# A change to a kernel

A Trainium2 kernel in raw Bass. Each change is traced through the code before it is run; then its result is given, and at the end why.

## The inputs

From the reference program:

~~~python
D_MODEL = 1024
BATCH = 1
SEQ = 512
DEPTH = 1
PLE_DIM = 256
N_HEADS = 8
HEAD_DIM = 64
N_KV_HEADS = 2
HEADS_PER_GROUP = N_HEADS // N_KV_HEADS
L_CMP = 32
D_STRIDE = 16
CMP_HIDDEN = 256
L_SLC = 64
N_SEL = 16
WINDOW = 512
Q_BLOCK = 128
N_BUCKETS = 32
MAX_EXACT = N_BUCKETS // 2
MAX_DISTANCE = 128
D_CONV = D_MODEL // 2
CONV_WIDTH = 31
D_FF = 2816
FFN_CONV_WIDTH = 3
EPS = 1e-6
NEG = -1e30
FORCE = 1e4
N_CONV_IN = 2 * D_CONV
N_Q = N_HEADS * HEAD_DIM
N_KV = 6 * N_KV_HEADS * HEAD_DIM
N_NSA_GATE = 3 * N_HEADS
N_MERGE = 2 * D_MODEL
N_IN = N_CONV_IN + N_Q + N_KV + N_NSA_GATE + N_MERGE
_first_inputs = first_inputs
_narrow_inputs = first_inputs
DEPTH_2 = 2
N_MIXERS = 2
N_HYENA = (DEPTH_2 + 1) // 2
N_RWKV = DEPTH_2 // 2
RMS_EPS = 1e-6
HY_ORDER = 2
HY_N_PROJ = HY_ORDER + 1
HY_SHORT_CONV = 3
HY_EMB = 33
HY_BANDS = (HY_EMB - 1) // 2
HY_FILTER_WIDTH = 64
HY_DECAY_TARGET = 1e-2
HY_FAST_DECAY_PCT = 0.3
HY_SLOW_DECAY_PCT = 1.5
RW_HEAD = 64
RW_DECAY_LORA = 64
def setup_inputs(seed=0):
    out = dict(first_inputs(seed))
    for name, value in second_inputs(seed + 1).items():
        if name != "x":
            out[name + "_2"] = value
    for name, value in third_inputs(seed + 2).items():
        if name != "x":
            out[name + "_3"] = value
    return out
def setup_inputs(seed=0):
    import zlib
    import numpy as np
    out = dict(_drawn_inputs(seed))
    spreads = {}
    factors = {}
    for name, (base, spread) in spreads.items():
        noise = np.random.default_rng([zlib.crc32(name.encode()), seed]).standard_normal(out[name].shape)
        drawn = base * np.exp(spread * noise) if base else spread * noise
        out[name] = jnp.asarray(drawn.astype(out[name].dtype))
    for name, factor in factors.items():
        out[name] = (out[name] * factor).astype(out[name].dtype)
    return out
~~~

## The kernel

This version passes the check below. Parts that the changes do not touch are left out, as marked.

~~~python
from contextlib import ExitStack
import numpy as np
import concourse.bass as bass
from concourse import mybir
ALU = mybir.AluOpType
ACT = mybir.ActivationFunctionType
F32 = mybir.dt.float32
F32R = mybir.dt.float32r
U32 = mybir.dt.uint32
AX = mybir.AxisListType.X
P = 128
SEQ = 512
D = 1024
KT = D // P
JT = SEQ // P
# ... lines 16 to 25 left out
        self.eng, self.sem, self.base, self.n = eng, sem, 0, 0
# ... lines 27 to 50 left out
        self.nc, self.aps, self.layout, self.ctx = nc, aps, layout, ctx
        self.weights = aps["weights"]
        self.total = self.weights.shape[0]
        self.first = 0
        self.cleared = []
        sb = self.sb
        self.ring = sb("weight_ring", [P, SLOTS, CHUNK])
# ... lines 58 to 66 left out
        at = self.layout["columns"][name][0]
        return self.cols[:, bass.ds(i + at, n)] if not isinstance(i, int) else self.cols[:, at + i:at + i + n]
    def con(self, name):
        at, n = self.layout["constants"][name]
# ... lines 71 to 77 left out
    def feed(self, sp, count, used, per=1, base=0):
# ... lines 79 to 91 left out
def stage(G, name, ctx, *semaphores):
    S = {s: G.nc.alloc_semaphore(f"{name}_{s}") for s in semaphores}
    def retire():
        for sem in G.cleared:
            G.nc.release_semaphore(sem)
        G.cleared = list(S.values())
        for sem in G.cleared:
            G.nc.gpsimd.sem_clear(sem)
    ctx.callback(retire)
    return S
# ... lines 102 to 122 left out
def project(pe, G, p, m, bank, rhs, k_tiles=KT, first_wait=None):
# ... lines 124 to 139 left out
def feed_forward(G, name, gain, taps, act_func, shift=0, keep=1.0):
# ... lines 141 to 145 left out
    with ExitStack() as ctx:
        S = stage(G, name, ctx, *RMS, "h_high", "h_split", "rounded", "split", "gate_val", "gate_free", "value_free", "centre", "tap",
                  "activated", "hidden", "tile_high", "tile_split", "down_used", "down_done", "added")
# ... lines 149 to 155 left out
        of = G.x if gain is None else G.hT
# ... lines 157 to 168 left out
        def _(pool):
            def low(p, i, h, up):
# ... lines 171 to 213 left out
        def _(act):
            def high(p, i, h, up):
# ... lines 216 to 315 left out
        at = 0
# ... lines 317 to 356 left out
TAPS = 31
# ... lines 358 to 400 left out
def front(G, T):
# ... lines 402 to 408 left out
    with ExitStack() as ctx:
        S = stage(G, "front", ctx, *RMS, "x_0", "x_1", "x_2", "x_3", "constants", "columns", "onehot", "looked_up", "rows_done", "stored",
                  "h_high", "h_split", "rounded", "split_by_pool", "split_by_dve", "split_ahead", "tile_done", "gate_done", "glu_done", "evacuated", "padded", "tap_done",
                  "gates_sum", "gates_done", "w2_copied", "hidden_sum", "hidden_bias", "hidden_done", "kv_sum", "kv_done",
                  "mg_sum", "mg_done", "conv_sum", "conv_mean", "centred", "conv_squared", "squares_sum", "var_done", "conv_root",
                  "conv_rstd", "scaled", "silu_done", "out_done", "mixed")
# ... lines 415 to 478 left out
        def _(pe):
# ... lines 480 to 489 left out
            def unit(n, bank, ready=None):
# ... lines 491 to 585 left out
        def _(act):
# ... lines 587 to 590 left out
            def high(n):
# ... lines 592 to 601 left out
            for n in range(18):
# ... lines 603 to 615 left out
                elif 12 <= n < 16:
                    m = n - 12
                    for odd in range(2):
                        of_rows = slice(64 * odd, 64 * odd + 64)
                        of = bass.AP(tensor=G.banks[of_rows, 4 + m, odd:odd + 1].tensor, offset=G.banks[of_rows, 4 + m, odd:odd + 1].offset,
# ... lines 621 to 676 left out
        def _(dve):
# ... lines 678 to 688 left out
            done = Link(dve, S["tap_done"])
# ... lines 690 to 692 left out
            def convolve(first, last):
                for n in range(first, last):
                    both, tap, t = n // (2 * TAPS), n % (2 * TAPS) // 2, n // (2 * TAPS) * 2 + n % 2
                    of, w = T.apad[:, t, tap:tap + SEQ], G.col("conv_w", t * TAPS + tap)
# ... lines 697 to 747 left out
def attention(G, T):
# ... lines 749 to 756 left out
    with ExitStack() as ctx:
        S = stage(G, "attn", ctx, "staged", "scored", "lowest", "expd", "turned", "copied", "weighed",
                  "inverted", "coefficient", "combined", "rounded", "split", "mg_sum", "mg_done")
# ... lines 760 to 833 left out
        def _(act):
            def high(f):
# ... lines 836 to 909 left out
        S = stage(G, "mix", ctx, "turned", "copied", "opened", "attn_done", "gated", "mixed", "mixed_high", "mixed_split",
                  "rounded", "split", "out_done", "added")
# ... lines 912 to 984 left out
def layer_embedding(G):
    nc = G.nc
    with ExitStack() as ctx:
        S = stage(G, "ple", ctx, *RMS, "p_loaded", "gate_sum", "gate_done", "embedded", "gated", "added")
# ... lines 989 to 993 left out
        def _(sp):
            sp.dma_start(pT[:, :, :], G.aps["pT"].rearrange("(k p) n -> p k n", p=P)).then_inc(S["p_loaded"], 16)
# ... lines 996 to 1032 left out
        S = stage(G, name, ctx, *RMS)
# ... lines 1034 to 1046 left out
def first_block(G):
    with ExitStack() as ctx:
        T = Shared()
        T.spread = G.nc.alloc_semaphore("bias_spread")
        T.W = G.sb("bias_tiles", [P, HEADS, BIAS_W], ctx=ctx)
        T.qT = G.sb("qT", [P, PER_GROUP, SEQ], ctx=ctx)
        T.kcol = G.sb("compress_columns", [P, 2, L_CMP // 2, GROUPS, N_CMP + 1], ctx=ctx)
        T.ksw = G.sb("keys_T", [P, 2, SEQ], ctx=ctx)
        T.vtok = G.sb("values", [P, JT, 256], ctx=ctx)
        T.gates = G.sb("branch_gates", [P, JT, 3 * HEADS], ctx=ctx)
        T.kcT = G.sb("compressed_keys_T", [P, N_CMP], ctx=ctx)
        T.vc = G.sb("compressed_values", [P, GROUPS * DH], ctx=ctx)
        T.h_parts = [G.sb("first_in_" + part, [P, KT, SEQ], F32R, ctx=ctx) for part in ("high", "low")]
        T.w_parts = [G.sb("first_weights_" + part, [P, 2, UNIT], F32R, ctx=ctx) for part in ("high", "low")]
# ... lines 1061 to 1064 left out
        T.o = G.sb("attn_out", [P, JT, SEQ], ctx=ctx)
        T.mgB = G.sb("merge_gates", [P, KT, SEQ], ctx=ctx)
# ... lines 1067 to 1105 left out
def lay_second(L, a):
    tile = lambda at, t: at + t * P + np.arange(P)
    wide = lambda v: np.concatenate([v, np.zeros((P - v.shape[0], v.shape[1]), np.float32)]) if v.shape[0] < P else v
# ... lines 1109 to 1141 left out
def hyena_filters(G, T):
    nc = G.nc
    with ExitStack() as ctx:
        S = stage(G, "filt", ctx, "decay_loaded", "layer_sum", "step", "sine_in", "sine_done", "filter_sum", "scaled", "added",
                  "spectra", "even_copied", "joined")
# ... lines 1147 to 1158 left out
        def _(sp):
            sp.dma_start(decay[:, :, :], G.aps["decay"].rearrange("(j p) n -> p j n", p=P)).then_inc(S["decay_loaded"], 16)
# ... lines 1161 to 1248 left out
def hyena_projection(G, T):
    nc = G.nc
    U_CHUNKS, X_CHUNKS = 4, 2
    with ExitStack() as ctx:
        S = stage(G, "hyin", ctx, *RMS, "edges", "tile_sum", "biased", "centre", "left", "right", "product", "h_high", "h_split", "rounded", "split")
# ... lines 1254 to 1288 left out
        def _(act):
            act.sem_inc(S["biased"], 8)
            def high(n):
# ... lines 1292 to 1310 left out
        def _(dve):
# ... lines 1312 to 1328 left out
            def u_chunk(p, i):
                for m in range(4):
                    n = 8 * i + 4 * p + m
                    convolve(p, i, m, n, c[:, m, :])
                    if m % 2:
                        dve.wait_ge(S["right"], 8 + n + 1)
                        dve.tensor_tensor(T.uT[:, 4 * i + 2 * p + m // 2, :], c[:, m - 1, :], c[:, m, :], ALU.mult)\
                           .then_inc(S["product"], 1)
                        dve.wait_ge(S["product"], 4 * i + 2 * p + m // 2 + 1)
# ... lines 1338 to 1342 left out
def hyena_convolution(G, T):
    nc = G.nc
    with ExitStack() as ctx:
        S = stage(G, "long", ctx, "turned", "copied", "spectra", "even_copied", "step", "joined", "product",
                  "back", "skipped", "gated", "out_done", "added")
# ... lines 1348 to 1362 left out
        def _(pe):
            for t in range(KT):
                of = parity(T.uT[:, t, :])
# ... lines 1366 to 1376 left out
            for m in range(KT):
                if m % 4 == 0:
                    pe.wait_ge(S["joined"], 8 if m else 6)
                    pe.wait_ge(S["product"], 8 if m else 4)
# ... lines 1381 to 1404 left out
        def _(dve):
            step = Link(dve, S["step"])
            def multiply(n):
# ... lines 1408 to 1421 left out
                for side, op in enumerate((ALU.add, ALU.subtract)):
                    step.mark(dve.tensor_tensor(k[:, 0, side, :], rr[:, 0, :], rr[:, 1, :], op))
                    ins = dve.tensor_tensor(k[:, 1, side, :], ri[:, 0, :], ri[:, 1, :], op)
                    ins.then_inc(S["product"], 1)
# ... lines 1426 to 1445 left out
        T = Shared()
        T.spectrum = G.sb("filter_spectrum", [P, 2, 2, 2, D], ctx=ctx)
        T.uT = G.sb("hyena_u_T", [P, KT, SEQ], ctx=ctx)
        T.x0T = G.sb("hyena_x0_T", [P, KT, SEQ], ctx=ctx)
# ... lines 1450 to 1452 left out
RW_CHUNK = 64
RW_N = 64
N_CHUNKS = SEQ // RW_CHUNK
LEVELS, FIRST_LEVEL = 6, 3
SUB = 1 << FIRST_LEVEL
LORA, GATE_LORA = 64, 128
RW_GN_EPS = RW_N * 1e-5
DECAY_SCALE = -float(np.exp(-0.5))
FWD, BWD = 0, 1
SPILLED = 7
def scan_masks():
    s, t = np.arange(P)[:, None], np.arange(P)[None]
    same = (s // RW_CHUNK) == (t // RW_CHUNK)
    out = []
    for l in range(FIRST_LEVEL, LEVELS):
        b = 1 << l
        m = ((s // (2 * b)) == (t // (2 * b))) & (s % (2 * b) >= b) & (t % (2 * b) < b)
        out += [m, m.T]
# ... lines 1471 to 1481 stand in the diff
    L.row_chunks(a["rw_w_k"][0])
    L.chunk(L.matrix(a["rw_w1"][0, 0]), L.matrix(a["rw_w1"][0, 1]), L.matrix(a["rw_a1"][0]), L.matrix(a["rw_g1"][0]), a["rw_g2"][0])
    L.chunk(wide(a["rw_w2"][0, 0]), wide(a["rw_w2"][0, 1]), np.roll(wide(a["rw_a2"][0]), LORA, 0))
# ... lines 1485 to 1493 left out
    same = np.arange(P)[:, None] // RW_N == np.arange(P)[None] // RW_N
    L.constant("mean64", same.astype(np.float32) / RW_N)
def spread(ap, n):
    return bass.AP(tensor=ap.tensor, offset=ap.offset, ap=[ap.ap[0], [0, n], ap.ap[1]])
def rwkv_projection(G, T):
# ... lines 1499 to 1506 left out
    RING, LRING, LBANKS = 4, 4, 6
# ... lines 1508 to 1510 left out
    with ExitStack() as ctx:
        S = stage(G, "rwin", ctx, *RMS, "neighbours", "edges", "delta", "lerped", "x_high", "x_low", "w_high", "w_low", "used", "summed_up",
                  "evacuated", "lora_in", "lora_used", "out_sum", "out_done", "g2_copied", "select", "raw", "keys_squared", "head_sum",
                  "floored", "rooted", "inverted", "norm_spread", "unit", "share", "mixed", "gained", "x_spilled", "unit_out",
                  "mixed_out", "gained_out", "v_out", *(f"staged_out_{m}" for m in range(KT)))
        sb = lambda name, shape, dt=F32: G.sb("rwin_" + name, shape, dt, ctx=ctx)
        xx, keys, kk, b = (sb(n, [P, KT, SEQ]) for n in ("xx", "k", "kk", "a"))
        staged = sb("staged", [P, KT, SEQ])
        x_parts = [sb("x_" + part, [P, RING, SEQ], F32R) for part in ("high", "low")]
        w_parts = [sb("weights_" + part, [P, 2, UNIT], F32R) for part in ("high", "low")]
# ... lines 1521 to 1528 left out
        xx_squares = lambda m: staged[:, m, :]
# ... lines 1530 to 1532 left out
        lora_at = {W0: (0, LORA), W1: (KT * LORA, LORA), A1: (2 * KT * LORA, LORA), G1: (3 * KT * LORA, GATE_LORA)}
        landed = lambda s: G.ring[:, G.slot(chunk_of(s)), s % 4 * UNIT:(s % 4 + 1) * UNIT]
        arrived = lambda eng, c: G.arrived(eng, c % 2, c // 2)
        @block.sync
# ... lines 1537 to 1542 stand in the diff
            for c in range(2):
                G.feed(sp, 1, S["w_low"], base=4 * c + 3)
                G.first += 1
            sp.wait_ge(S["g2_copied"], 1)
            G.feed(sp, 1, S["out_sum"], base=G1)
            G.first += 1
            sp.dma_start(heads_out, G.aps["head_select"][0:2 * KT, KT * 2 * KT:].rearrange("p (n t) -> p n t", n=2)).then_inc(S["select"], 16)
            for n in range(2 * KT):
                sp.wait_ge(S["out_done"], DECAY + n + 1)
                spill(n // 2, 5 + n % 2, staged[:, n % KT, :], f"staged_out_{n % KT}")
            G.feed(sp, 1, S["out_sum"], base=N_OUT - 1)
            G.first += 1
            for m in range(KT):
                sp.wait_ge(S["unit"], m + 1)
                spill(m, 2, kk[:, m, :], "unit_out")
# ... lines 1558 to 1560 left out
            for n, m in enumerate((*range(1, KT), 0)):
                sp.wait_ge(S["mixed"], n + 1)
                spill(m, 1, keys[:, m, :], "mixed_out")
            for m in range(KT):
                sp.wait_ge(S["evacuated"], KT + m + 1)
                spill(m, 0, staged[:, m, :], f"staged_out_{m}")
# ... lines 1567 to 1583 stand in the diff
            rms_pe(pe, G, S, xx, 7)
            def projection(q):
                for k in range(KT):
                    s = q * KT + k
# ... lines 1588 to 1590 left out
                    for m in range(KT):
                        if k == 0 and q == 2:
                            pe.wait_ge(S["evacuated"], KT + m + 1)
# ... lines 1594 to 1600 left out
            pe.wait_ge(S["evacuated"], KT)
            arrived(pe, LORA_CHUNK)
            w = G.ring[:, G.slot(LORA_CHUNK), :]
            for l, outs in enumerate(((A1,), (W0, W1), (G1,))):
                for k in range(KT):
                    pe.wait_ge(S["lora_in"], l * KT + k + 1)
                    for o in outs:
                        at, width = lora_at[o]
                        low = LORA if o == A1 else 0
# ... lines 1610 to 1623 left out
            for n in range(A2, N_OUT):
# ... lines 1625 to 1633 left out
                if n >= DECAY + KT:
                    m = n - DECAY - KT
                    pe.wait_ge(S["inverted"], 1)
                    if m >= 2:
                        pe.wait_ge(S["unit"], m - 1)
                    pe.matmul(G.banks[:, 6 + m % 2, :], spread_out(m), inverse, start=True, stop=True).then_inc(S["norm_spread"], 1)
            pe.wait_ge(S["out_done"], N_OUT)
            pe.wait_ge(S["unit"], KT)
# ... lines 1642 to 1644 left out
        def _(act):
# ... lines 1646 to 1668 left out
            for m in range(KT):
                act.wait_ge(S["summed_up"], m + 1)
                act.activation(keys[:, m, :], G.banks[:, m, :], ACT.Copy).then_inc(S["evacuated"], 1)
# ... lines 1672 to 1685 left out
            for n in range(A2, N_OUT):
                act.wait_ge(S["out_sum"], n + 1)
                of = G.banks[:, n % LBANKS, :]
# ... lines 1689 to 1704 left out
            for s in range(KT + 1, STEPS):
# ... lines 1706 to 1708 left out
                if s % KT == 0:
                    q = s // KT - 1
                    for m in range(KT):
                        act.wait_ge(S["summed_up"], q * KT + m + 1)
                        act.wait_ge(S[f"staged_out_{m}"], 16 * 2)
                        act.activation(staged[:, m, :], G.banks[:, m, :], ACT.Copy).then_inc(S["evacuated"], 1)
                        if m == 1:
                            w_high(s + 1)
            for m in range(KT):
                act.wait_ge(S["summed_up"], 2 * KT + m + 1)
                act.wait_ge(S[f"staged_out_{m}"], 16 * 3)
                act.activation(staged[:, m, :], G.banks[:, m, :], ACT.Copy).then_inc(S["evacuated"], 1)
        @block.vector
        def _(dve):
# ... lines 1723 to 1774 left out
            for m in range(KT):
                dve.wait_ge(S["evacuated"], m + 1)
# ... lines 1777 to 1787 left out
            for m in range(KT):
                dve.wait_ge(S["norm_spread"], m + 1)
                dve.tensor_tensor(kk[:, m, :], kk[:, m, :], G.banks[:, 6 + m % 2, :], ALU.mult).then_inc(S["unit"], 1)
                if m == 2:
                    w_low(KT + 1)
            for s in range(KT + 1, STEPS):
# ... lines 1794 to 1810 left out
                else:
                    dve.tensor_tensor(b[:, m, :], b[:, m, :], kk[:, m, :], ALU.mult).then_inc(S["gained"], 1)
            dve.tensor_tensor(b[:, 0, :], b[:, 0, :], kk[:, 0, :], ALU.mult).then_inc(S["gained"], 1)
        G.first += 8
def rwkv_scan(G, T):
    nc = G.nc
# ... lines 1817 to 1828 stand in the diff
        NG = G.sb("scan_NG", [P, 2, 2, JT, 2, P], ctx=ctx)
        AR = G.sb("scan_AR", [P, 2, JT, 2, P], ctx=ctx)
        KB = G.sb("scan_KB", [P, 2, 2, SEQ], ctx=ctx)
# ... lines 1832 to 1834 left out
        X = G.sb("scan_X", [P, 2, 2, JT, P], ctx=ctx)
        Y = G.sb("scan_Y", [P, 2, 2, JT, P], ctx=ctx)
        NA = G.sb("scan_NA", [P, 2, 2, JT, P], ctx=ctx)
        tok = G.sb("scan_tok", [P, 2, 2, JT, P], ctx=ctx)
        compact = G.sb("scan_compact", [P, 2 * JT, SUB], ctx=ctx)
        factor = G.sb("scan_factor", [P, SUB, 2 * JT, SUB], ctx=ctx)
        small = G.sb("scan_small", [P, 2 * JT, SUB], ctx=ctx)
        product = G.sb("scan_product", [P, 2 * JT, SUB], ctx=ctx)
        vt = G.sb("scan_v", [P, JT, P], ctx=ctx)
        pe_end = G.sb("scan_decay", [P, 2, N_CHUNKS], ctx=ctx)
        state = G.sb("scan_state", [P, 2, N_CHUNKS, RW_N], ctx=ctx)
        bonus = G.sb("scan_bonus", [P, SEQ], ctx=ctx)
        masks = G.sb("scan_masks_sb", list(G.aps["scan_masks"].shape), ctx=ctx)
        block = ctx.enter_context(nc.Block())
        B = lambda d, n: G.banks[:, 4 * d + n, :]
        Z = lambda d, h: KB[:, d, h, 0:JT * RW_CHUNK]
        added = lambda b: b[:, JT * RW_CHUNK:]
        def opened(x, l, d):
            return x.rearrange("p j (n e s) -> p j n e s", e=2, s=1 << l)[:, :, :, d, :]
        def joined(z, l):
            return z[:, 0:JT * RW_CHUNK].rearrange("p (j n s) -> p j n s", j=JT, s=1 << l)
# ... lines 1856 to 1864 stand in the diff
        order = [list(range(N_CHUNKS)), list(range(N_CHUNKS))[::-1]]
        heads = [slice(0, RW_N), slice(RW_N, P)]
        inv, F, E1, E2 = (ex[:, n, :] for n in range(4))
        final = lambda d: F if d == FWD else ex[:, 4, :]
        r, k, kk, b, v = (ld[:, n, :] for n in range(5))
        def needer(eng):
            return lambda u, name, n: eng.wait_ge(S[name], PER[name] * u + n)
# ... lines 1872 to 1878 stand in the diff
                    sp.wait_ge(S["v_sum"], i)
                    sp.wait_ge(S["bonus_done"], i)
# ... lines 1881 to 1886 stand in the diff
        @block.tensor
        def _(pe):
            need = needer(pe)
            pe.wait_ge(S["masks_loaded"], 16)
            def tokens(u):
                d = u % 2
                need(u, "operands", 1)
                for n, of in enumerate((AR[:, d, :, 0, :], hat[:, d, 0, :], hat[:, d, 1, :])):
                    for j in range(JT):
                        src = of[:, j, :] if n == 0 else of[:, j * P:(j + 1) * P]
# ... lines 1897 to 1921 left out
            def spread_blocks(u):
# ... lines 1923 to 1926 left out
                mm.then_inc(S["spread_sum"], 1)
# ... lines 1928 to 1949 left out
            def values_carried(u):
                d, i = u % 2, u // 2
                pe.wait_ge(S["v_done"], i + 1)
                for h in range(2):
# ... lines 1954 to 1957 left out
                    mm.then_inc(S["nv_sum"], 1)
            def solved(u):
                d = u % 2
                for h in range(2):
# ... lines 1962 to 1965 left out
                    mm.then_inc(S["ua_sum"], 1)
            def transitions(u):
                d = u % 2
                need(u, "ua_done", 2)
                pe.sem_inc(S["go"], 1)
# ... lines 1971 to 1997 left out
            def state_step(u, n):
# ... lines 1999 to 2004 left out
                pe.sem_inc(S["go"], 1)
                for h in range(2):
                    of = psi[heads[h], d, order[d][0], :] if n == 1 else state[heads[h], d, n, :]
# ... lines 2008 to 2010 left out
            def past(u):
# ... lines 2012 to 2015 left out
                pe.sem_inc(S["go"], 1)
                for n in range(1, N_CHUNKS):
                    c = order[d][n]
                    for h in range(2):
                        of = psi[heads[h], d, order[d][0], :] if n == 1 else state[heads[h], d, n, :]
# ... lines 2021 to 2066 left out
        def _(act):
            need = needer(act)
            def ends(u):
                d = u % 2
                need(u, "exponents", 1)
                act.activation(pe_end[:, d, :], F[:, RW_CHUNK - 1::RW_CHUNK], ACT.Exp, scale=DECAY_SCALE).then_inc(S["sums_read"], 1)
# ... lines 2073 to 2079 left out
            def tokens(u):
                d = u % 2
                for n in range(3):
                    need(u, "token_sum", n + 1)
                    of = B(d, 1 + n).rearrange("p (j t) -> p j t", j=JT)
# ... lines 2085 to 2096 left out
            def turned(u, l):
                d = u % 2
                for h in range(2):
                    need(u, "y_sum", 2 * (l - FIRST_LEVEL + 1) + h + 1)
                    act.activation(Y[:, d, h, :, :], B(d, 2 + h).rearrange("p (j t) -> p j t", j=JT), ACT.Copy).then_inc(S["y_done"], 1)
            def values_carried(u):
                d = u % 2
                for h in range(2):
                    need(u, "nv_sum", h + 1)
                    act.activation(NA[:, d, h, :, 0:RW_N], B(d, 2 + h)[:, 0:JT * RW_N].rearrange("p (j v) -> p j v", j=JT), ACT.Copy)\
                       .then_inc(S["nv_done"], 1)
            def solved(u):
                d = u % 2
                for h in range(2):
                    need(u, "ua_sum", h + 1)
                    act.activation(X[:, d, h, :, :], B(d, h).rearrange("p (j t) -> p j t", j=JT), ACT.Copy, scale=-1.0)\
                       .then_inc(S["ua_done"], 1)
# ... lines 2114 to 2116 left out
            def factors(u):
                need(u, "spread_sum", 1)
                act.activation(factor[:, :, :, :], B(1 - u % 2, 0).rearrange("p (n m c) -> p n m c", n=SUB, m=2 * JT), ACT.Copy)\
                   .then_inc(S["spread_done"], 1)
# ... lines 2121 to 2139 left out
                    sides()
                    whole(u + 1)
                turned(u, LEVELS - 1)
                solved(u)
# ... lines 2144 to 2150 stand in the diff
                if i:
                    dve.wait_ge(S["bonus_stored"], 16 * i)
                dve.scalar_tensor_tensor(out=bonus[:, :], in0=r, scalar=G.col("rw_r_k", i), in1=k, op0=ALU.mult, op1=ALU.mult)\
                   .then_inc(S["bonus_in"], 1)
            def summed(u):
# ... lines 2156 to 2158 left out
                dve.tensor_tensor_scan(F, reset, ld[:, 5 + d, :], 0.0, ALU.mult, ALU.add).then_inc(S["scanned"], 1)
            def exponents(u):
                d = u % 2
                lw = ld[:, 5 + d, :]
                total = F[:, RW_CHUNK - 1::RW_CHUNK]
                total = bass.AP(tensor=total.tensor, offset=total.offset, ap=[total.ap[0], total.ap[1], [0, RW_CHUNK]])
# ... lines 2165 to 2182 left out
            def masked(u, w):
                d = u % 2
                for h in range(2):
                    for jp in range(2):
                        need(u, "gram_sum", 4 * w + 2 * h + jp + 1)
                        dve.tensor_tensor((MH, NG)[w][:, d, h, 2 * jp:2 * jp + 2, :, :].rearrange("p j w t -> p j (w t)"),
                                          B(d, 2 * h + jp).rearrange("p (j n) -> p j n", j=2), spread(gram_mask(d, w), 2),
# ... lines 2190 to 2202 stand in the diff
                d = u % 2
                need(u, "spread_done", 1)
                need(u, "unit", 1)
                for step in range(SUB - 1):
                    k = SUB - 1 - step if d == FWD else step
                    to = slice(0, k) if d == FWD else slice(k + 1, SUB)
                    n = to.stop - to.start
                    if step:
                        need(u, "small", step)
                    column = small[:, :, k:k + 1]
                    column = bass.AP(tensor=column.tensor, offset=column.offset, ap=[column.ap[0], column.ap[1], [0, n]])
                    dve.tensor_tensor(product[:, :, to], factor[:, to, :, k].rearrange("p n m -> p m n"), column, ALU.mult)\
                       .then_inc(S["product"], 1)
                    need(u, "product", step + 1)
                    dve.tensor_tensor(small[:, :, to], small[:, :, to], product[:, :, to], ALU.add).then_inc(S["small"], 1)
                need(u, "small", SUB - 1)
                for h in range(2):
                    of = small[:, h * JT:(h + 1) * JT, :]
                    of = bass.AP(tensor=of.tensor, offset=of.offset, ap=[of.ap[0], of.ap[1], [0, P // SUB], of.ap[2]])
                    mask = bass.AP(tensor=same_sub.tensor, offset=same_sub.offset, ap=[same_sub.ap[0], [0, JT], [SUB, P // SUB], [1, SUB]])
                    dve.tensor_tensor(X[:, d, h, :, :].rearrange("p j (n c) -> p j n c", c=SUB), of, mask, ALU.mult).then_inc(S["x_done"], 1)
# ... lines 2224 to 2257 left out
            def state_step(u, n):
# ... lines 2259 to 2262 left out
                for h in range(2):
                    ins = dve.tensor_tensor(state[heads[h], d, n + 1, :], B(d, 2 + h)[heads[h], n * RW_N:(n + 1) * RW_N],
                                            psi[heads[h], d, order[d][n], :], ALU.add)
                ins.then_inc(S["state_done"], 1)
            def past(u):
# ... lines 2268 to 2270 left out
                span = slice(RW_CHUNK, SEQ) if d == FWD else slice(0, SEQ - RW_CHUNK)
# ... lines 2272 to 2275 left out
            def bonus_times_value(i):
                dve.wait_ge(S["bonus_sum"], i + 1)
                dve.scalar_tensor_tensor(out=bonus[:, :], in0=B(FWD, 1), scalar=float(RW_N), in1=v, op0=ALU.mult, op1=ALU.mult)\
                   .then_inc(S["bonus_done"], 1)
            summed(0)
# ... lines 2281 to 2286 stand in the diff
                    masked(u, 0)
                    compacted(u)
                if behind:
# ... lines 2290 to 2320 left out
def rwkv_output(G, T):
# ... lines 2322 to 2324 left out
    with ExitStack() as ctx:
        S = stage(G, "rwout", ctx, "select", "x_loaded", *(f"bonus_in_{s}" for s in range(RING)), "rounded", "split", "mean_sum", "centred",
                  "squared", "var_sum", "floored", "rooted", "inverted", "gate_sum", "gate_copied", "offset", "norm_spread", "scaled",
                  "plus", "gated", "y_high", "y_split", "out_done", "added")
# ... lines 2329 to 2340 left out
        def _(sp):
            def load_bonus(m):
                sp.dma_start(bonus[:, m % RING, :], T.bonus_dram.ap()[m]).then_inc(S[f"bonus_in_{m % RING}"], 16)
            sp.dma_start(select[:, :], G.aps["head_select"][:, 0:KT * 2 * KT]).then_inc(S["select"], 16)
            sp.dma_start(heads_out[:, :], G.aps["head_select"][0:2 * KT, KT * 2 * KT:]).then_inc(S["select"], 16)
# ... lines 2346 to 2429 left out
        def _(dve):
# ... lines 2431 to 2434 left out
            dve.tensor_scalar(inverse[:, :], G.banks[0:2 * KT, 0, :], 1.0 / RW_N, RW_GN_EPS, ALU.mult, ALU.add).then_inc(S["floored"], 1)
# ... lines 2436 to 2460 left out
def rwkv(G):
    nc = G.nc
    with ExitStack() as ctx:
        T = Shared()
        T.spill = nc.dram_tensor("rwkv_operands", [KT, P, SPILLED * SEQ], F32, kind="Internal")
        T.bonus_dram = nc.dram_tensor("rwkv_bonus", [KT, P, SEQ], F32, kind="Internal")
        T.x_dram = nc.dram_tensor("rwkv_residual", [KT, P, SEQ], F32, kind="Internal")
        T.sg = G.sb("rwkv_gate", [P, SEQ], ctx=ctx)
        T.g2 = G.sb("rwkv_g2", [P, D], ctx=ctx)
# ... lines 2470 to 2478 left out
M_HEADS, M_DIM = 4, 512
# ... lines 2480 to 2489 left out
    at = 4 * M_WIDTH
# ... lines 2491 to 2532 left out
    for n, at in (("hq", hq), ("hf", hq + D), ("hg", hq + 3 * D), ("ga", hq + 4 * D), ("gb", hq + 5 * D)):
# ... lines 2534 to 2541 left out
def mlstm(G, T):
    nc = G.nc
    UNITS = 16
    with ExitStack() as ctx:
        S = stage(G, "mlstm", ctx, "loaded", "if_sum", "if_done", "magnitude", "exp_done", "log_done", "step", "rows_done",
                  "floor_in", "floor_done", "pairs_sum", "spread_sum", "spread_done", "x_high", "x_split", "rows_zeroed", "rows_rounded", "rows_split",
                  "picked", "edges", "rounded", "split", "used", "biased", "conv_done", "silu_done", "v_sum", "v_done", "o_sum", "o_done",
                  "diag_done", "weights_done", "score_sum", "weighed", "den_sum", "num_sum", "inverted", "y_done", "mean_done", "centred",
                  "squared", "rooted", "var_in", "gated", "turned", "head_done")
        nM = G.sb("minus_max", [P, M_HEADS, SEQ], ctx=ctx)
        ucol = G.sb("gate_columns", [P, N_PAIRS + JT, M_HEADS], ctx=ctx)
        masks = G.sb("third_masks_sb", list(G.aps["third_masks"].shape), ctx=ctx)
        wif = G.sb("gate_w", [P, KT * 2 * M_HEADS], ctx=ctx)
        small = G.sb("gate_small", [M_HEADS, 4 * JT], ctx=ctx)
# ... lines 2556 to 2571 left out
        def _(sp):
            sp.dma_start(wif[:, :], G.aps["w_if"]).then_inc(S["loaded"], 16)
            sp.dma_start(masks[:, :], G.aps["third_masks"]).then_inc(S["loaded"], 16)
            for at in (0, 32):
                sp.dma_start(brows[at:at + M_HEADS, :, :], G.aps["bias_rows3"].rearrange("h (s n) -> h s n", s=3)).then_inc(S["loaded"], 16)
# ... lines 2577 to 2593 left out
        def _(pe):
            def columns(h, s):
                for m in range(4):
# ... lines 2597 to 2600 left out
                    if s == 1:
                        pe.wait_ge(S["spread_done"], M_HEADS + 1)
# ... lines 2603 to 2640 left out
            for h in range(M_HEADS):
                if h == M_HEADS - 1:
                    pe.wait_ge(S["spread_done"], 1)
                bank = 4 + h % 3
                pe.matmul(G.banks[:, bank, :], pick[:, h * P:(h + 1) * P], nm, start=True, stop=True).then_inc(S["spread_sum"], 1)
# ... lines 2646 to 2682 left out
        def _(act):
# ... lines 2684 to 2697 left out
            act.activation(T.pick[:, :], masks[:, SEQ + P:SEQ + P + M_HEADS * P], ACT.Copy).then_inc(S["picked"], 1)
# ... lines 2699 to 2701 left out
            for n, to in enumerate((ig, fg)):
                act.wait_ge(S["if_sum"], n + 1)
                act.activation(to, G.banks[0:M_HEADS, 4 + n, :], ACT.Identity, bias=G.col("m_if_bias", n)[0:M_HEADS, :]).then_inc(S["if_done"], 1)
# ... lines 2705 to 2712 left out
            for h in range(M_HEADS):
                act.wait_ge(S["spread_sum"], h + 1)
                act.activation(nM[:, h, :], G.banks[:, 4 + h % 3, :], ACT.Copy).then_inc(S["spread_done"], 1)
            act.wait_ge(S["pairs_sum"], 1)
            act.activation(ucol[:, :, :], G.banks[:, 7, 0:4 * (N_PAIRS + JT)].rearrange("p (q h) -> p q h", h=M_HEADS), ACT.Copy)\
               .then_inc(S["spread_done"], 1)
            act.wait_ge(S["rows_split"], 1)
            for h in range(M_HEADS):
# ... lines 2721 to 2727 left out
                act.wait_ge(S["spread_done"], M_HEADS + 1)
                for a in range(JT):
                    for j in range(a, JT):
                        of = dg[:, a, :] if j == a else nM[:, h, j * P:(j + 1) * P]
# ... lines 2732 to 2753 left out
        def _(dve):
            step = Link(dve, S["step"])
            def convolve(h, s):
                for m in range(4):
# ... lines 2758 to 2761 left out
                    for tap in range(M_TAPS):
                        of = z[:, m, tap:tap + SEQ]
# ... lines 2764 to 2779 left out
            low = T.brows[32:32 + M_HEADS, :, :]
            dve.tensor_tensor(low, brows[32:32 + M_HEADS, :, :], low.bitcast(F32), ALU.subtract).then_inc(S["rows_split"], 1)
# ... lines 2782 to 2804 left out
            for h in range(M_HEADS):
                convolve(h, 1)
                dve.wait_ge(S["spread_done"], M_HEADS + 1)
                for a in range(JT):
                    dve.tensor_tensor(dg[:, a, :], nM[:, h, a * P:(a + 1) * P], masks[:, SEQ:SEQ + P], ALU.add).then_inc(S["diag_done"], 1)
# ... lines 2810 to 2835 left out
def hgrn(G, T):
    nc = G.nc
    HH = 4
    IN = 7
    ALL = IN + 2
    UNITS = 16
    PER = dict(q_done=4, f_done=4, f_ready=4, k_done=4, v_sum=4, v_done=4, g_done=4,
# ... lines 2843 to 2847 left out
    with ExitStack() as ctx:
        S = stage(G, "hgrn", ctx, "loaded", "go", "rounded", "split", "used", *PER)
# ... lines 2850 to 2852 left out
        masks = G.sb("hgrn_masks", [P, IN * P], U32, ctx=ctx)
# ... lines 2854 to 2859 left out
        def diagonal(e):
            of = w[:, e, 0, :]
# ... lines 2862 to 2865 left out
        def needer(eng, i):
            return lambda name, n: eng.wait_ge(S[name], PER[name] * i + n)
# ... lines 2868 to 3238 left out
def kernel(**inputs):
# ... lines 3240 to 3243 left out
    aps = {n: nc.dram_tensor(n, v.shape, mybir.dt.from_np(v.dtype), kind="ExternalInput").ap() for n, v in arrays.items()}
    aps["out"] = nc.dram_tensor("out", (D, SEQ), F32, kind="ExternalOutput").ap()
# ... lines 3246 to 3248 left out
~~~

## The check

Each version is built for the chip and then run in the instruction-level simulator with its race detector on. The run must end, and the outputs must be finite and agree with the reference within bounds. A version can fail by a data race, a semaphore race, a deadlock, NaN or inf, wrong values, a read of memory that it has not written, or a refusal by the build. The simulator fills memory that was never written with NaN and refuses most reads of bytes that still belong to an earlier tile.

## Change 1, to the kernel above

~~~diff
--- before.py
+++ after.py
@@ -1471,11 +1471,11 @@
     for before, upto in ((same & (s < t), same & (s <= t)), (same & (s > t), same & (s >= t))):
         before, upto = before.astype(np.float32), upto.astype(np.float32)
         out += [-before, upto, before, upto]
-    out.append(np.broadcast_to((np.arange(SEQ) % RW_CHUNK != 0)[None], (P, SEQ)))
     out.append(np.tile(np.eye(RW_N), (2, 1)))
     block = s // SUB == t // SUB
     out += [block, s % SUB == np.arange(SUB)[None]]
     out += [block & (s % SUB == n) for n in range(SUB)]
+    out.append(np.broadcast_to((np.arange(SEQ) % RW_CHUNK != 0)[None], (P, SEQ)))
     return np.concatenate([o.astype(np.float32) for o in out], 1)
 def lay_rwkv(L, a):
     wide = lambda v: np.concatenate([v, np.zeros((P - v.shape[0], v.shape[1]), np.float32)])
@@ -1537,6 +1537,9 @@
         def _(sp):
             def spill(m, n, of, sem):
                 sp.dma_start(T.spill.ap()[m, :, n * SEQ:(n + 1) * SEQ], of).then_inc(S[sem], 16)
+            def spill_tiles(low, high, n, of, sem):
+                to = T.spill.ap()[low:high + 1, :, n * SEQ:(n + 1) * SEQ].rearrange("t p n -> p t n")
+                sp.dma_start(to, of[:, low:high + 1, :]).then_inc(S[sem], 16)
             sp.dma_start(T.x_dram.ap().rearrange("t p n -> p t n"), G.x[:, :, :]).then_inc(S["x_spilled"], 16)
             sp.dma_start(select[:, :], G.aps["head_select"][:, 0:KT * 2 * KT]).then_inc(S["select"], 16)
             first = G.first
@@ -1567,17 +1570,19 @@
             for c in range(2):
                 G.feed(sp, 1, S["w_low"], base=2 * KT + 4 * c + 3)
                 G.first += 1
-            for n, m in enumerate((*range(1, KT), 0)):
-                sp.wait_ge(S["gained"], n + 1)
-                spill(m, 3, b[:, m, :], "gained_out")
-            for m in range(KT):
-                sp.wait_ge(S["evacuated"], 2 * KT + m + 1)
-                spill(m, 4, staged[:, m, :], "v_out")
+            for done, low, high in ((4, 1, 4), (7, 5, 7), (8, 0, 0)):
+                sp.wait_ge(S["gained"], done)
+                spill_tiles(low, high, 3, b, "gained_out")
+            for low, high in ((0, 2), (3, 5), (6, 7)):
+                sp.wait_ge(S["evacuated"], 2 * KT + high + 1)
+                spill_tiles(low, high, 4, staged, "v_out")
             sp.wait_ge(S["x_spilled"], 16)
             for m in range(KT):
                 sp.wait_ge(S[f"staged_out_{m}"], 16 * 3)
-            for sem in ("unit_out", "mixed_out", "gained_out", "v_out"):
+            for sem in ("unit_out", "mixed_out"):
                 sp.wait_ge(S[sem], 16 * KT)
+            for sem in ("gained_out", "v_out"):
+                sp.wait_ge(S[sem], 16 * 3)
             G.first = first
         @block.tensor
         def _(pe):
@@ -1817,12 +1822,12 @@
     HALVES = 2 * KT
     PER = dict(scanned=1, tails=1, exponents=1, sums_read=2, exps=1, operands=2, token_sum=3, token_done=3, gram_sum=8, gram_done=8,
                z_sum=6, z_done=6, x_sum=6, x_done=8, y_sum=8, y_done=8,
-               block_masked=2, compacted=1, unit=1, spread_sum=1, spread_done=1, product=SUB - 1, small=SUB - 1, nv_sum=2, nv_done=2, ua_sum=2, ua_done=2,
+               block_masked=5, compacted=1, unit=1, spread_sum=1, spread_done=1, product=SUB - 1, small=SUB - 1, nv_sum=2, nv_done=2, ua_sum=2, ua_done=2,
                phi_sum=2, phi_done=2, psi_done=2, own_sum=1, own_done=1, read_sum=1, read_done=1, state_sum=6, state_done=6, past_sum=1,
                past_done=1)
     PER_TURN = dict(decays_loaded=16, loaded=16, bonus_in=1, bonus_sum=1, bonus_done=1, bonus_stored=16, v_sum=1, v_done=1)
     with ExitStack() as ctx:
-        S = stage(G, "scan", ctx, "masks_loaded", "go", *PER, *PER_TURN)
+        S = stage(G, "scan", ctx, "masks_loaded", "reset_loaded", "go", *PER, *PER_TURN)
         ld = G.sb("scan_in", [P, SPILLED, SEQ], ctx=ctx)
         ex = G.x[:, 0:5, :]
         MH = G.sb("scan_MH", [P, 2, 2, JT, 2, P], ctx=ctx)
@@ -1856,9 +1861,10 @@
         at = 2 * (LEVELS - FIRST_LEVEL) * P
         level_mask = lambda l, d: masks[:, (2 * (l - FIRST_LEVEL) + d) * P:(2 * (l - FIRST_LEVEL) + d + 1) * P]
         gram_mask = lambda d, w: masks[:, at + (2 * d + w) * 2 * P:at + (2 * d + w + 1) * 2 * P]
-        reset = masks[:, at + 8 * P:at + 8 * P + SEQ]
-        eye = masks[:, at + 8 * P + SEQ:at + 8 * P + SEQ + RW_N]
-        at_sub = at + 8 * P + SEQ + RW_N
+        eye = masks[:, at + 8 * P:at + 8 * P + RW_N]
+        at_sub = at + 8 * P + RW_N
+        at_reset = at_sub + P + SUB + SUB * P
+        reset = masks[:, at_reset:at_reset + SEQ]
         same_sub = masks[:, at_sub:at_sub + P]
         unit_sub = masks[:, at_sub + P:at_sub + P + SUB]
         pick = lambda n: masks[:, at_sub + P + SUB + n * P:at_sub + P + SUB + (n + 1) * P]
@@ -1872,7 +1878,7 @@
         @block.sync
         def _(sp):
             need = needer(sp)
-            sp.dma_start(masks[:, :], G.aps["scan_masks"]).then_inc(S["masks_loaded"], 16)
+            sp.dma_start(masks[:, at_reset:], G.aps["scan_masks"][:, at_reset:]).then_inc(S["reset_loaded"], 16)
             for i in range(KT):
                 if i:
                     need(2 * i - 1, "operands", 2)
@@ -1881,6 +1887,8 @@
                 of = T.spill.ap()[i].rearrange("p (a n) -> p a n", a=SPILLED)
                 sp.dma_start(ld[:, 5:7, :], of[:, 5:7, :]).then_inc(S["decays_loaded"], 16)
                 sp.dma_start(ld[:, 0:5, :], of[:, 0:5, :]).then_inc(S["loaded"], 16)
+                if i == 0:
+                    sp.dma_start(masks[:, 0:at_reset], G.aps["scan_masks"][:, 0:at_reset]).then_inc(S["masks_loaded"], 16)
                 sp.wait_ge(S["bonus_done"], i + 1)
                 sp.dma_start(T.bonus_dram.ap()[i], bonus[:, :]).then_inc(S["bonus_stored"], 16)
             sp.wait_ge(S["bonus_stored"], 16 * KT)
@@ -2144,7 +2152,7 @@
         @block.vector
         def _(dve):
             need = needer(dve)
-            dve.wait_ge(S["masks_loaded"], 16)
+            dve.wait_ge(S["reset_loaded"], 16)
             tiles = lambda a: a.rearrange("p (j t) -> p j t", j=JT)
             def bonus_product(i):
                 dve.wait_ge(S["loaded"], 16 * (i + 1))
@@ -2190,13 +2198,15 @@
                                           ALU.mult).then_inc(S["gram_done"], 1)
             def compacted(u):
                 d = u % 2
-                wide = lambda h: Y[:, d, h, :, :]
                 for h in range(2):
                     need(u, "gram_done", 2 * h + 2)
-                    dve.tensor_tensor(wide(h), MH[:, d, h, :, 0, :], spread(same_sub, JT), ALU.mult).then_inc(S["block_masked"], 1)
-                need(u, "block_masked", 2)
-                dve.tensor_reduce(compact[:, :, :], Y[:, d, :, :, :].rearrange("p h j (n c) -> p (h j) c n", c=SUB), AX, ALU.add)\
-                   .then_inc(S["compacted"], 1)
+                    dve.tensor_tensor(Y[:, d, h, :, :], MH[:, d, h, :, 0, :], spread(same_sub, JT), ALU.mult).then_inc(S["block_masked"], 1)
+                wide = Y[:, d, :, :, :].rearrange("p h j t -> p (h j) t")
+                for step, n in enumerate((P // 2, P // 4, P // 8)):
+                    need(u, "block_masked", 2 + step)
+                    dve.tensor_tensor(wide[:, :, 0:n], wide[:, :, 0:n], wide[:, :, n:2 * n], ALU.add).then_inc(S["block_masked"], 1)
+                need(u, "block_masked", 5)
+                dve.tensor_tensor(compact[:, :, :], wide[:, :, 0:SUB], wide[:, :, SUB:2 * SUB], ALU.add).then_inc(S["compacted"], 1)
                 one = bass.AP(tensor=unit_sub.tensor, offset=unit_sub.offset, ap=[unit_sub.ap[0], [0, 2 * JT], unit_sub.ap[1]])
                 dve.tensor_copy(small[:, :, :], one).then_inc(S["unit"], 1)
             def substituted(u):
@@ -2281,6 +2291,7 @@
             exponents(0)
             bonus_product(0)
             operands(0)
+            dve.wait_ge(S["masks_loaded"], 16)
             for u in range(HALVES + 1):
                 here, behind, ahead = u < HALVES, u > 0, u + 1 < HALVES
                 if here:
~~~

### Trace

1. The hunks in order.
 - `scan_masks` moves the [P, 512] reset table from behind the gram masks to the end.
 - `rwkv_projection` gains `spill_tiles`, which writes several [P, 512] tiles in one DMA.
 - Its tail sends `b` (spill column 3) and `staged` (column 4) in three DMAs each, and the final waits become 16 * 3.
 - `PER["block_masked"]` goes from 2 to 5, and `reset_loaded` is a new semaphore.
 - The offsets `reset`, `eye` and `at_sub` change, and `at_reset` is new.
 - The sync queue loads `masks` in two pieces.
 - DVE first waits on `reset_loaded`. It waits on `masks_loaded` only after `operands(0)`.
 - `compacted` replaces `tensor_reduce` with four halving adds on `Y`.

2. Mask layout. `at` = 2 * 3 * 128 = 768 after the level masks. The two direction groups add 8 * 128 = 1024, giving 1792. `eye` occupies 1792:1856, so `at_sub` = 1856. `block` is 1856:1984, `unit_sub` 1984:1992, and the eight picks 1992:3016. `at_reset` = 1856 + 128 + 8 + 1024 = 3016, and reset runs 3016:3528. The total width is unchanged at 3528, so the table and every printed slice agree. The two loads, 0:3016 and 3016:3528, cover it exactly without overlap.

3. Spill shapes. For `(4, 1, 4)` the DRAM side is [4, 128, 512] turned to [128, 4, 512], and the SBUF side is `b[:, 1:5, :]`, also [128, 4, 512]. Partition is dim 0 on the SBUF side, and the later dims stay within the row of its partition, as the Trainium skill's SBUF page requires. For `(8, 0, 0)` both sides are [128, 1, 512]. Together the ranges 1:4, 5:7 and 0 cover tiles 0 to 7 once each. For v, 0:2, 3:5 and 6:7 do likewise.

4. Is each tile complete when its group leaves? The old order on `gained` was tiles 1 to 7, then 0. Count 4 means tiles 1 to 4, count 7 reaches tile 7, and the last printed DVE multiply, on tile 0, makes 8. For v, `evacuated` has 16 counts before the last ACT loop, whose copy m makes 16 + m + 1. The waits are 19, 22 and 24, for high = 2, 5 and 7. All increments come on the producing copies. The sources are final.

5. Can the later grouping block a producer? ACT's v copy waits for `staged_out_m` at 48. Its third transfer is spilled in the earlier `evacuated` KT + m + 1 loop, which is unchanged and precedes these waits in the sync stream. No feed sits between the new groups. The weight feeds for the last chunks are already issued, so the queue holds back nothing that the printed producers need.

6. Completion counts. Three DMAs raise `gained_out` to 48 and three raise `v_out` to 48. The waits ask for 48, so all have landed before the scan reads the spill; 128 would now never have been reached, and that wait is gone. The DMA page warns about intermediate values of a shared semaphore, but here only the full total is awaited. `unit_out` and `mixed_out` still get eight DMAs each.

7. Does splitting the load create a cycle? On the sync queue for i = 0, the guard `if i` skips the waits. Reset, decays, operands and then the other masks are issued, all before `sp.wait_ge(S["bonus_done"], 1)`. PE is held by `masks_loaded` at 16, but that DMA depends on no compute. DVE's `operands(0)` can await ACT's exponentials, and those rest on DVE's scan and exponents. No printed line makes them await PE.

8. Does DVE read a mask too early? `summed(0)` reads `reset`, awaited by `reset_loaded` at 16. `bonus_product(0)` reads `r`, `k` and the `rw_r_k` column. `exponents` as printed reads F and `lw`. Its tail and the body of `operands` are left out, so nothing is claimed for them. `masked(0, 0)`, the first printed DVE use of gram masks, and then `same_sub` and `unit_sub`, stand behind the added `masks_loaded` wait. PE keeps its own wait. The masks DMA may be in flight while DVE reads reset, but columns 3016 onward are disjoint from 0:3016.

9. The fold by hand. The old reduce gave, for each (h j) and c in 0..7, the sum over n of column 8n + c. Step 0: n = 64, columns 0:64 plus 64:128. Step 1: n = 32, 0:32 plus 32:64. Step 2: n = 16, 0:16 plus 16:32. The last add takes 0:8 plus 8:16 into `compact`. Every offset is a multiple of 8, so c is kept and all 16 blocks enter. With the block mask only one block per row is nonzero, so the changed order of addition costs no accuracy.

10. Ordering within the fold. For u = 0, the two mask products make `block_masked` 2. The adds wait for 2, 3 and 4 and raise it to 3, 4 and 5, and the last add waits for 5. For u = 1 the base is 5: waits 7, 8, 9 and 10. For u = 15 the base is 75, with waits 77 to 80 and a final value of 80. Five increments per unit match `PER`. The VectorE page says DRAIN does not make same-engine read-after-write safe; each of these reads has its semaphore wait. Each in-place add writes exactly its first input's range and never its second's, and the last add writes `compact`, so the partial-overlap hazard is absent.

11. Legality and reuse of `Y`. `wide` merges h (step 512) and j (step 128) into one dim of 8 with step 128, which is uniform; each operand is [128, 8, n] fp32 in SBUF, starting at partition 0. `compact` is [128, 8, 8], matching. The last read of `Y` still carries `compacted`, the same completion signal as the removed reduce, so a later ACT write to `Y` ordered through it remains ordered. All additional writes to `Y` finish before that read starts.

12. Semaphore space. The scan stage has 49 names with `reset_loaded`, and the stage releases older ones; one more than before is well below mlstm's larger printed list. `reset_loaded` is awaited by DVE before the stage ends, so its clear follows a completed increment.

13. Weighing. No printed line yields a fault. The riskiest new access is the in-place halving on `Y`, closed by `need(u, "block_masked", 2 + step)` with the period of 5. Next is the early DVE prologue, closed for the printed reads by `reset_loaded` and by the `masks_loaded` wait ahead of the unit loop. The remaining doubt lies in the omitted body of `operands`. The forecast is a pass.

Verdict before the run: it passes the check (chance of passing: 92 in 100).

### Result

The version passed the check.

## Why change 1 passed

A near version failed with a data race:

~~~text
RaceCondition: Single-core race (core 0)
READ(weight_ring) without proper synchronization with prior op WRITE(weight_ring) that updates weights_landed_0 to 528, but this READ only waited on weights_landed_0 >= 512. The prior op is SDMA packets on HWDGE queue of SP (qSPDynamicHW) engines 0,1,2,3,4,5,6,7,8,9,10,11,12,13,14,15 (#97 on engine 0).
[cut]
~~~

From that version to this one (the hunks that bear on the fault; 3 others are left out):

~~~diff
--- before.py
+++ after.py
@@ -1571,10 +1571,10 @@
                 G.feed(sp, 1, S["w_low"], base=2 * KT + 4 * c + 3)
                 G.first += 1
-            for done, first, last in ((4, 1, 4), (7, 5, 7), (8, 0, 0)):
+            for done, low, high in ((4, 1, 4), (7, 5, 7), (8, 0, 0)):
                 sp.wait_ge(S["gained"], done)
-                spill_tiles(first, last, 3, b, "gained_out")
-            for first, last in ((0, 2), (3, 5), (6, 7)):
-                sp.wait_ge(S["evacuated"], 2 * KT + last + 1)
-                spill_tiles(first, last, 4, staged, "v_out")
+                spill_tiles(low, high, 3, b, "gained_out")
+            for low, high in ((0, 2), (3, 5), (6, 7)):
+                sp.wait_ge(S["evacuated"], 2 * KT + high + 1)
+                spill_tiles(low, high, 4, staged, "v_out")
             sp.wait_ge(S["x_spilled"], 16)
             for m in range(KT):
~~~

The tail of the sync function most easily broke in its Python names. That function saves `first = G.first`, advances `G.first` while it feeds weights, and ends with `G.first = first`. The passing loops bind other names: `for done, low, high in ((4, 1, 4), (7, 5, 7), (8, 0, 0)):` and `for low, high in ((0, 2), (3, 5), (6, 7)):`. The saved index survives, so the engine functions built afterwards address the right ring slots and landing counts.

The near version wrote `for first, last in ((0, 2), (3, 5), (6, 7)):` in that same function. Its last trip leaves `first` at 6, so the unchanged restore line sets `G.first` to 6 instead of the saved chunk index. Later `G.slot` and `G.arrived` calls then work from a wrong base. The message fits: a read of `weight_ring` with only `weights_landed_0 >= 512` waited for, where the write brings it to 528, one 16-step landing more.

The message does not name the reader. That 512 is left over from an earlier stage's wait, the new waits being too low to add anything, is likely; the bodies of `slot` and `arrived` are left out.

The rule comes from the code: in Python a loop target rebinds a local of the same function.

The trace in hindsight. The forecast was right, but no step checked the saved `first` against the new loop names. Steps 3 to 6 settle the tile cover, readiness, queue order and totals of 48, which recount correctly; step 5 looked at feeds and never at the `G.first = first` restore.

Step 12 is false in "well below mlstm's larger printed list": the scan stage has 49 names, the printed mlstm list 46. The pass settles that semaphores suffice in the build.

Step 4 rests on left-out DVE lines for the order of `gained`. Steps 7 and 8 leave the body of `operands` open; the pass settles that doubt for the simulator only. Chip behaviour was not run.

To carry over. When a change adds loop variables to an engine function that saves builder state in a local and restores it at the end, check that no new loop target reuses the saved name, because the functions built later take their slots and wait counts from it.
